# FFN weight row sums for the seven-product scheme: part of them moved to accumulating DRAM-to-DRAM DMAs, and the scheme extended to every pair from block 2 on

A Trainium2 kernel in Tile, reviewed for correctness before it was run.

## The reference

~~~python
import jax, jax.numpy as jnp
from jax import lax
import numpy as np
D_MODEL = 2048
BATCH = 1
SEQ = 256
DEPTH = 1
GLA_HEADS = 4
GLA_DK = D_MODEL // 16
GLA_DV = D_MODEL // 8
GLA_GATE_RANK = 16
GLA_GATE_TAU = 16.0
GLA_CHUNK = 64
CONV_WIDTH = 4
NSA_HEADS = 8
NSA_KV_HEADS = 2
NSA_GROUP = NSA_HEADS // NSA_KV_HEADS
NSA_HEAD_DIM = 128
CMP_BLOCK = 32
CMP_STRIDE = 16
CMP_HIDDEN = 128
SEL_BLOCK = 64
SEL_TOPK = 16
WINDOW = 512
Q_BLOCK = 128
D_FF = -(-8 * D_MODEL // (3 * 256)) * 256
EPS = 1e-6
NEG = -1e30
GLA_QK = GLA_HEADS * GLA_DK
GLA_VW = GLA_HEADS * GLA_DV
GLA_QKV = 2 * GLA_QK + GLA_VW
NSA_QW = NSA_HEADS * NSA_HEAD_DIM
NSA_KVW = NSA_KV_HEADS * NSA_HEAD_DIM
MIX_WIDTH = GLA_VW + NSA_QW
PROJ_SIZES = (GLA_QKV, GLA_GATE_RANK, GLA_VW, NSA_QW, NSA_KVW, NSA_KVW, NSA_KVW, NSA_KVW, NSA_KVW, NSA_KVW, 3 * NSA_HEADS)
PROJ_WIDTH = sum(PROJ_SIZES)
kernel_name = 'hybrid_gla_nsa_block'
def rms_norm(u, g):
    uf = u.astype(jnp.float32)
    y = uf * lax.rsqrt(jnp.mean(uf * uf, axis=-1, keepdims=True) + EPS)
    return (y * g.astype(jnp.float32)).astype(u.dtype)
def causal_short_conv(u, w):
    s = u.shape[1]
    up = jnp.pad(u, ((0, 0), (CONV_WIDTH - 1, 0), (0, 0)))
    return sum(up[:, i:i + s] * w[i] for i in range(CONV_WIDTH))
def gla_mixer(q, k, v, gate_lr, out_gate, gate_w2, gate_b, norm_g):
    b_, s, _ = q.shape
    h, c = GLA_HEADS, GLA_CHUNK
    n_chunks = s // c
    log_a = jax.nn.log_sigmoid((gate_lr @ gate_w2 + gate_b).astype(jnp.float32)) / GLA_GATE_TAU
    def chunks(u, d):
        return u.reshape(b_, n_chunks, c, h, d).transpose(1, 0, 3, 2, 4)
    qc = chunks(q.astype(jnp.float32) * GLA_DK ** -0.5, GLA_DK)
    kc = chunks(k.astype(jnp.float32), GLA_DK)
    vc = chunks(v.astype(jnp.float32), GLA_DV)
    gc = chunks(log_a, GLA_DK)
    causal = jnp.tril(jnp.ones((c, c), dtype=bool))[:, :, None]
    def step(state, inp):
        qi, ki, vi, gi = inp
        b = jnp.cumsum(gi, axis=2)
        o_inter = jnp.einsum('bhtd,bhde->bhte', qi * jnp.exp(b), state)
        decay = jnp.exp(jnp.where(causal, b[:, :, :, None, :] - b[:, :, None, :, :], -jnp.inf))
        scores = jnp.einsum('bhtd,bhsd,bhtsd->bhts', qi, ki, decay)
        o_intra = jnp.einsum('bhts,bhse->bhte', scores, vi)
        b_last = b[:, :, -1:, :]
        state = (jnp.exp(b_last[:, :, 0, :])[..., None] * state
                 + jnp.einsum('bhsd,bhse->bhde', ki * jnp.exp(b_last - b), vi))
        return state, o_inter + o_intra
    state0 = jnp.zeros((b_, h, GLA_DK, GLA_DV), jnp.float32)
    _, o = lax.scan(step, state0, (qc, kc, vc, gc))
    o = o.transpose(1, 0, 3, 2, 4).reshape(b_, s, h, GLA_DV)
    o = rms_norm(o, norm_g) * jax.nn.silu(out_gate.astype(jnp.float32)).reshape(b_, s, h, GLA_DV)
    return o.reshape(b_, s, GLA_VW).astype(q.dtype)
def nsa_mixer(q, kc_raw, vc_raw, ks_raw, vs_raw, kw_raw, vw_raw, gate_logits,
              q_g, kc_g, ks_g, kw_g, k_pos, k_w1, k_w2, v_pos, v_w1, v_w2):
    b_, s, _ = q.shape
    hk, g, dh = NSA_KV_HEADS, NSA_GROUP, NSA_HEAD_DIM
    n_cmp = (s - CMP_BLOCK) // CMP_STRIDE + 1
    n_sel_blocks = s // SEL_BLOCK
    n_sel = min(SEL_TOPK, n_sel_blocks)
    scale = dh ** -0.5
    def heads(u, n):
        return u.reshape(b_, s, n, dh).transpose(0, 2, 1, 3)
    qh = rms_norm(heads(q, NSA_HEADS), q_g).reshape(b_, hk, g, s, dh)
    cmp_idx = jnp.arange(n_cmp)[:, None] * CMP_STRIDE + jnp.arange(CMP_BLOCK)[None, :]
    def compress(u, pos, w1, w2):
        blocks = u[:, :, cmp_idx] + pos
        flat = blocks.reshape(b_, hk, n_cmp, CMP_BLOCK * dh)
        return jax.nn.silu(flat @ w1) @ w2
    k_cmp = rms_norm(compress(heads(kc_raw, hk), k_pos, k_w1, k_w2), kc_g)
    v_cmp = compress(heads(vc_raw, hk), v_pos, v_w1, v_w2)
    cmp_end = jnp.arange(n_cmp) * CMP_STRIDE + CMP_BLOCK - 1
    c_start = jnp.arange(n_cmp)[:, None] * CMP_STRIDE
    s_start = jnp.arange(n_sel_blocks)[None, :] * SEL_BLOCK
    overlap = jnp.clip(jnp.minimum(c_start + CMP_BLOCK, s_start + SEL_BLOCK)
                       - jnp.maximum(c_start, s_start), 0, None).astype(jnp.float32) / CMP_STRIDE
    k_sel = rms_norm(heads(ks_raw, hk), ks_g).reshape(b_, hk, n_sel_blocks, SEL_BLOCK, dh)
    v_sel = heads(vs_raw, hk).reshape(b_, hk, n_sel_blocks, SEL_BLOCK, dh)
    win_pad = ((0, 0), (0, 0), (WINDOW, 0), (0, 0))
    k_win = jnp.pad(rms_norm(heads(kw_raw, hk), kw_g), win_pad)
    v_win = jnp.pad(heads(vw_raw, hk), win_pad)
    gates = jax.nn.sigmoid(gate_logits.astype(jnp.float32)).reshape(b_, s, hk, g, 3).transpose(0, 2, 3, 1, 4)
    gather_blocks = jax.vmap(jax.vmap(lambda blk, ix: blk[ix]))
    sel_offsets = jnp.arange(SEL_BLOCK)
    win_offsets = jnp.arange(WINDOW + Q_BLOCK)
    sel_ids = jnp.arange(n_sel_blocks)
    def query_block(s0):
        t = s0 + jnp.arange(Q_BLOCK)
        qb = lax.dynamic_slice_in_dim(qh, s0, Q_BLOCK, axis=3)
        sc = jnp.einsum('bhgqd,bhnd->bhgqn', qb, k_cmp).astype(jnp.float32) * scale
        mc = cmp_end[None, :] <= t[:, None]
        pc = jax.nn.softmax(jnp.where(mc, sc, NEG), axis=-1) * mc
        o_cmp = jnp.einsum('bhgqn,bhnd->bhgqd', pc.astype(v_cmp.dtype), v_cmp)
        imp = jnp.einsum('bhgqn,nj->bhqj', pc, overlap)
        jt = (t // SEL_BLOCK)[:, None]
        forced = (sel_ids == 0) | (sel_ids == jt) | (sel_ids == jt - 1)
        imp = jnp.where(sel_ids > jt, -jnp.inf, jnp.where(forced, jnp.inf, imp))
        _, idx = lax.top_k(imp, n_sel)
        ks = gather_blocks(k_sel, idx).reshape(b_, hk, Q_BLOCK, n_sel * SEL_BLOCK, dh)
        vs = gather_blocks(v_sel, idx).reshape(b_, hk, Q_BLOCK, n_sel * SEL_BLOCK, dh)
        kpos = (idx[..., None] * SEL_BLOCK + sel_offsets).reshape(b_, hk, Q_BLOCK, n_sel * SEL_BLOCK)
        ms = (kpos <= t[:, None])[:, :, None]
        ss = jnp.einsum('bhgqd,bhqkd->bhgqk', qb, ks).astype(jnp.float32) * scale
        ps = jax.nn.softmax(jnp.where(ms, ss, NEG), axis=-1)
        o_sel = jnp.einsum('bhgqk,bhqkd->bhgqd', ps.astype(vs.dtype), vs)
        kwb = lax.dynamic_slice_in_dim(k_win, s0, WINDOW + Q_BLOCK, axis=2)
        vwb = lax.dynamic_slice_in_dim(v_win, s0, WINDOW + Q_BLOCK, axis=2)
        wpos = s0 - WINDOW + win_offsets
        dist = t[:, None] - wpos[None, :]
        mw = (wpos[None, :] >= 0) & (dist >= 0) & (dist < WINDOW)
        sw = jnp.einsum('bhgqd,bhkd->bhgqk', qb, kwb).astype(jnp.float32) * scale
        pw = jax.nn.softmax(jnp.where(mw, sw, NEG), axis=-1)
        o_win = jnp.einsum('bhgqk,bhkd->bhgqd', pw.astype(vwb.dtype), vwb)
        gb = lax.dynamic_slice_in_dim(gates, s0, Q_BLOCK, axis=3)
        return gb[..., 0:1] * o_cmp + gb[..., 1:2] * o_sel + gb[..., 2:3] * o_win
    n_blocks = s // Q_BLOCK
    out = lax.map(query_block, jnp.arange(n_blocks) * Q_BLOCK)
    out = out.transpose(1, 0, 4, 2, 3, 5).reshape(b_, s, NSA_QW)
    return out.astype(q.dtype)
def hybrid_layer(x, attn_norm_g, w_in, gla_conv_w, gla_gate_w2, gla_gate_b, gla_norm_g,
                 nsa_q_norm_g, nsa_kc_norm_g, nsa_ks_norm_g, nsa_kw_norm_g,
                 cmp_k_pos, cmp_k_w1, cmp_k_w2, cmp_v_pos, cmp_v_w1, cmp_v_w2,
                 w_out, ffn_norm_g, w_gate, w_up, w_down):
    n = rms_norm(x, attn_norm_g)
    proj = n @ w_in
    offsets = np.cumsum(PROJ_SIZES)[:-1].tolist()
    (g_qkv, g_lr, g_out, nq, kc, vc, ks, vs, kw, vw, ng) = jnp.split(proj, offsets, axis=-1)
    g_qkv = jax.nn.silu(causal_short_conv(g_qkv, gla_conv_w))
    gq, gk, gv = jnp.split(g_qkv, [GLA_QK, 2 * GLA_QK], axis=-1)
    gla_out = gla_mixer(gq, gk, gv, g_lr, g_out, gla_gate_w2, gla_gate_b, gla_norm_g)
    nsa_out = nsa_mixer(nq, kc, vc, ks, vs, kw, vw, ng,
                        nsa_q_norm_g, nsa_kc_norm_g, nsa_ks_norm_g, nsa_kw_norm_g,
                        cmp_k_pos, cmp_k_w1, cmp_k_w2, cmp_v_pos, cmp_v_w1, cmp_v_w2)
    h = x + jnp.concatenate([gla_out, nsa_out], axis=-1) @ w_out
    m = rms_norm(h, ffn_norm_g)
    return h + (jax.nn.silu(m @ w_gate) * (m @ w_up)) @ w_down
def setup_inputs(seed: int = 0) -> dict:
    key = jax.random.key(seed)
    ks = jax.random.split(key, 22)
    def dense(k, shape, fan_in):
        return jax.random.normal(k, shape, jnp.float32) * fan_in ** -0.5
    def gain(k, d):
        return 1.0 + 0.02 * jax.random.normal(k, (DEPTH, d), jnp.float32)
    dh = NSA_HEAD_DIM
    return {
        'x': jax.random.normal(ks[0], (BATCH, SEQ, D_MODEL), jnp.float32),
        'attn_norm_g': gain(ks[1], D_MODEL),
        'w_in': dense(ks[2], (DEPTH, D_MODEL, PROJ_WIDTH), D_MODEL),
        'gla_conv_w': dense(ks[3], (DEPTH, CONV_WIDTH, GLA_QKV), CONV_WIDTH),
        'gla_gate_w2': dense(ks[4], (DEPTH, GLA_GATE_RANK, GLA_QK), GLA_GATE_RANK),
        'gla_gate_b': 0.02 * jax.random.normal(ks[5], (DEPTH, GLA_QK), jnp.float32),
        'gla_norm_g': gain(ks[6], GLA_DV),
        'nsa_q_norm_g': gain(ks[7], dh),
        'nsa_kc_norm_g': gain(ks[8], dh),
        'nsa_ks_norm_g': gain(ks[9], dh),
        'nsa_kw_norm_g': gain(ks[10], dh),
        'cmp_k_pos': 0.1 * jax.random.normal(ks[11], (DEPTH, CMP_BLOCK, dh), jnp.float32),
        'cmp_k_w1': dense(ks[12], (DEPTH, CMP_BLOCK * dh, CMP_HIDDEN), CMP_BLOCK * dh),
        'cmp_k_w2': dense(ks[13], (DEPTH, CMP_HIDDEN, dh), CMP_HIDDEN),
        'cmp_v_pos': 0.1 * jax.random.normal(ks[14], (DEPTH, CMP_BLOCK, dh), jnp.float32),
        'cmp_v_w1': dense(ks[15], (DEPTH, CMP_BLOCK * dh, CMP_HIDDEN), CMP_BLOCK * dh),
        'cmp_v_w2': dense(ks[16], (DEPTH, CMP_HIDDEN, dh), CMP_HIDDEN),
        'w_out': dense(ks[17], (DEPTH, MIX_WIDTH, D_MODEL), MIX_WIDTH),
        'ffn_norm_g': gain(ks[18], D_MODEL),
        'w_gate': dense(ks[19], (DEPTH, D_MODEL, D_FF), D_MODEL),
        'w_up': dense(ks[20], (DEPTH, D_MODEL, D_FF), D_MODEL),
        'w_down': dense(ks[21], (DEPTH, D_FF, D_MODEL), D_FF),
    }
def reference(x, attn_norm_g, w_in, gla_conv_w, gla_gate_w2, gla_gate_b, gla_norm_g,
              nsa_q_norm_g, nsa_kc_norm_g, nsa_ks_norm_g, nsa_kw_norm_g,
              cmp_k_pos, cmp_k_w1, cmp_k_w2, cmp_v_pos, cmp_v_w1, cmp_v_w2,
              w_out, ffn_norm_g, w_gate, w_up, w_down):
    for l in range(DEPTH):
        x = hybrid_layer(x, attn_norm_g[l], w_in[l], gla_conv_w[l], gla_gate_w2[l], gla_gate_b[l],
                         gla_norm_g[l], nsa_q_norm_g[l], nsa_kc_norm_g[l], nsa_ks_norm_g[l],
                         nsa_kw_norm_g[l], cmp_k_pos[l], cmp_k_w1[l], cmp_k_w2[l], cmp_v_pos[l],
                         cmp_v_w1[l], cmp_v_w2[l], w_out[l], ffn_norm_g[l], w_gate[l], w_up[l],
                         w_down[l])
    return x
_drawn_inputs = setup_inputs
def setup_inputs(seed=0):
    import zlib
    import numpy as np
    out = dict(_drawn_inputs(seed))
    spreads = {}
    factors = {'attn_norm_g': 4.508,
     'gla_gate_w2': 4.034,
     'gla_gate_b': 187.674,
     'gla_norm_g': 6.426,
     'nsa_q_norm_g': 8.0,
     'nsa_kc_norm_g': 200.0,
     'nsa_ks_norm_g': 8.0,
     'nsa_kw_norm_g': 8.0,
     'cmp_k_pos': 8.0,
     'ffn_norm_g': 13.061,
     'cmp_v_pos': 8.0}
    for name, (base, spread) in spreads.items():
        noise = np.random.default_rng([zlib.crc32(name.encode()), seed]).standard_normal(out[name].shape)
        drawn = base * np.exp(spread * noise) if base else spread * noise
        out[name] = __import__('jax').numpy.asarray(drawn.astype(out[name].dtype))
    for name, factor in factors.items():
        out[name] = (out[name] * factor).astype(out[name].dtype)
    return out
~~~

## The kernel before

This version passed the check below.

Parts that the change does not touch are left out, as marked.

~~~python
from contextlib import ExitStack, nullcontext
import concourse.bass as bass
import concourse.tile as tile
from concourse import mybir
from concourse._compat import with_exitstack
from concourse.masks import make_identity
F32 = mybir.dt.float32
F32R = mybir.dt.float32r
BF16 = mybir.dt.bfloat16
AF = mybir.ActivationFunctionType
ALU = mybir.AluOpType
AX = mybir.AxisListType
P = 128
S = 256
NT = S // P
D = 2048
KT = D // P
DFF = 5632
FB = 512
NFB = DFF // FB
EPS = 1e-6
NEG = -1e30
ISQ = 128.0 ** -0.5
NCMP = 15
TAU = 16.0
WARM = (3, 2, 1)
LINE = 256
LEVELS = (1, 2, 4, 8, 16, 32, 64)
MASKED = LEVELS[1:]
M_UP, M_LOW = len(MASKED), len(MASKED) + 1
C_LR, C_GO, C_NQ, C_KC, C_KS, C_KW, C_NG = 2048, 2064, 3088, 4112, 4624, 5136, 5648
@with_exitstack
def kernel_body(
    ctx: ExitStack, tc: tile.TileContext, x, attn_norm_g, w_in, conv_w, gate_w2, gate_b, gla_norm_g,
    q_g, kc_g, ks_g, kw_g, k_pos, k_w1, k_w2, v_pos, v_w1, v_w2, w_out, ffn_norm_g, w_gate, w_up, w_down,
    out,
):
    nc = tc.nc
    act, mm = nc.scalar.activation, nc.tensor.matmul
    TT, TS, STT = nc.vector.tensor_tensor, nc.vector.tensor_scalar, nc.vector.scalar_tensor_tensor
    kp = ctx.enter_context(tc.tile_pool(name="kp", bufs=1))
    gp = ctx.enter_context(tc.tile_pool(name="gp", bufs=1))
    pp = ctx.enter_context(tc.tile_pool(name="pp", bufs=8, space=bass.MemoryType.PSUM))
    dp = ctx.enter_context(tc.tile_pool(name="dp", bufs=1, space=bass.MemoryType.DRAM))
    cp = tc.alloc_tile_pool(name="cp", bufs=1)
    s1p = tc.alloc_tile_pool(name="s1p", bufs=1)
    s2p = tc.alloc_tile_pool(name="s2p", bufs=1)
    wp = tc.alloc_tile_pool(name="wp", bufs=2)
    n_tiles = [0]
    def slot(pool, tag, bufs, align=None):
        def f(shape, dt=F32):
            n_tiles[0] += 1
            return pool.tile([P] + list(shape), dt, tag=tag, bufs=bufs, name=f"{tag}_{n_tiles[0]}", align_bytes=align)
        return f
    g4, g2, g1, small = slot(gp, "g4", 24, LINE), slot(s2p, "g2", 13), slot(s1p, "g1", 7), slot(s1p, "sm", 12)
    def bank():
        n_tiles[0] += 1
        return pp.tile([P, 512], F32, tag="bank", name=f"bank_{n_tiles[0]}")
    def behind(op):
        return tc.issue_after(op.ins) if op is not None else nullcontext()
    def f32(t):
        return t.bitcast(F32)
    urgent, later, background = [], [], []
    asleep = {}
    def side():
        for task in urgent:
            asleep[task] = max(asleep.get(task, 0) - 1, 0)
        for queue in (urgent, later):
            while True:
                task = next((t for t in (urgent if queue is urgent else later[:1]) if not asleep.get(t)), None)
                if task is None:
                    break
                try:
                    asleep[task] = next(task) or 0
                    return
                except StopIteration:
                    queue.remove(task)
    def drain(queue):
        while queue:
            for _ in queue.pop(0):
                pass
    def drive(mains, pace):
        credit = 0.0
        for m in mains:
            for units in m:
                count[0] += units
                if background and 0 < rate[0] <= count[0]:
                    count[0] = 0
                    if next(background[0], None) is None:
                        background.pop(0)
                credit += units
                while credit >= pace:
                    side()
                    credit -= pace
    count, rate = [0], [0]
    last = {}
    def weight(tag, nk, w, bufs, dt=F32R):
        n_tiles[0] += 1
        if tag == "raw":
            t = wp.tile([P, 4 * 536], dt, tag=tag, bufs=bufs, name=f"{tag}_{n_tiles[0]}")
            return t[:, :nk * w].rearrange("p (k w) -> p k w", w=w)
        line = LINE // 4
        t = wp.tile([P, 2, 9 * line], dt, tag=tag, bufs=bufs, name=f"{tag}_{n_tiles[0]}", align_bytes=LINE)
        return t[:, :nk, :w]
    def load(src, nk, w):
        r = weight("raw", nk, w, 3, F32)
        last["dma"] = nc.sync.dma_start(r, src)
        return r
    def split(r, nk, w, k0=0, fine=False):
        res = []
        for k in range(k0, nk, 2):
            h, o = weight("hi", 2, w, 4), weight("lo", 2, w, 4)
            for i, n in ((0, 1), (1, 1)) if fine else ((0, 2),):
                act(h[:, i:i + n], r[:, k + i:k + i + n], AF.Copy)
                last["d"] = TT(o[:, i:i + n], r[:, k + i:k + i + n], f32(h[:, i:i + n]), ALU.subtract)
            res += [(h[:, 0], o[:, 0]), (h[:, 1], o[:, 1])]
        return res
    def fetch(mat, k0, nk, c0, w):
        return load(mat[k0 * P:(k0 + nk) * P, c0:c0 + w].rearrange("(k p) w -> p k w", p=P), nk, w)
    xv = x.rearrange("(t p) d -> p t d", p=P)
    NQ = 4
    def load_x(q):
        xt = g4([NT, 512])
        nc.sync.dma_start(xt, xv[:, :, q * 512:(q + 1) * 512])
        return xt
    def small_loads():
        nc.sync.dma_start(rows[0:16, :], ffn_norm_g.rearrange("o (c p) -> (o c) p", p=P))
        for i, a in enumerate((q_g, kc_g, ks_g, kw_g)):
            nc.sync.dma_start(rows[16 + i:17 + i, :], a)
        nc.sync.dma_start(rows2[0:64, :], conv_w.rearrange("o i (c p) -> (o i c) p", p=P))
        nc.sync.dma_start(rows2[64:96, :], k_pos[0])
        nc.sync.dma_start(rows2[96:128, :], v_pos[0])
        for at in (0, 32, 64):
            nc.sync.dma_start(w2b[at:at + 16, :], gate_w2[0])
        for at in (16, 48):
            nc.sync.dma_start(w2b[at:at + 1, :], gate_b)
        nc.sync.dma_start(gng, gla_norm_g.to_broadcast([P, 256]))
        nc.sync.dma_start(cw2[:, 0, :], k_w2[0])
        nc.sync.dma_start(cw2[:, 1, :], v_w2[0])
    wi = w_in[0]
    W0 = 528
    rows0, rows, rows2 = g1([P]), g1([P]), g1([P])
    w2b, w2r = g2([512]), cp.tile([P, 512], F32R, name="w2r")
    gng = cp.tile([P, 256], F32, name="gng")
    cw2 = cp.tile([P, 2, P], F32, name="cw2")
    x_sb, first = [g4([NT, 512])], [weight("raw", 4, W0, 3, F32)]
    nc.sync.dma_start(x_sb[0][:, :, 0:256], xv[:, :, 0:256])
    nc.scalar.dma_start(rows0[0:16, :], attn_norm_g.rearrange("o (c p) -> (o c) p", p=P))
    for i in range(2):
        nc.sync.dma_start(first[0][:, i], wi[i * P:(i + 1) * P, C_LR:C_LR + W0])
    nc.sync.dma_start(x_sb[0][:, :, 256:512], xv[:, :, 256:512])
    nc.sync.dma_start(first[0][:, 2:4], wi[2 * P:4 * P, C_LR:C_LR + W0].rearrange("(k p) w -> p k w", p=P))
    x_sb.append(load_x(1))
    first.append(weight("raw", 4, W0, 3, F32))
    for c in range(2):
        last["dma"] = nc.sync.dma_start(
            first[1][:, 2 * c:2 * c + 2], wi[(4 + 2 * c) * P:(6 + 2 * c) * P, C_LR:C_LR + W0].rearrange("(k p) w -> p k w", p=P))
    x_sb += [load_x(2), load_x(3)]
# ... lines 159 to 162 left out
    def warm_up(n):
        for _ in range(n):
            mm(wb[:, :256], warm[:, 0, :], warm, start=True, stop=True)
    warm_up(WARM[0])
    ident = kp.tile([P, P], F32, name="ident")
    make_identity(nc, ident)
    mhalf = kp.tile([P, 16], F32, name="mhalf")
    nc.gpsimd.memset(mhalf, -0.5)
    def transpose(o, i, n=P):
        return nc.tensor.transpose(o, i, ident[:n, :n])
    def rsqrt_(o, i):
        nc.gpsimd.tensor_tensor(o, i, mhalf[:i.shape[0], :i.shape[1]], ALU.pow)
    done = set()
    cols = kp.tile([P, 164], F32, name="cols")
# ... lines 177 to 182 left out
    kgain = cp.tile([P, 3], F32, name="kgain")
    def third_group(to, src, low):
        act(to[:96], src[:96], AF.Copy)
        TT(to[low], src[low], f32(to[low]), ALU.subtract)
    def cols_rest():
        for _ in range(8):
            yield
        nc.gpsimd.memset(w2b, 0.0)
        with behind(last["dma"]):
            small_loads()
        for _ in range(20):
# ... lines 194 to 198 left out
        nc.vector.tensor_copy(cols[:, 16:36], pc[:, P:P + 20])
        TS(kgain, gains[:, 1:4], gains[:, 0:1], None, ALU.mult)
        third_group(w2r, w2b, slice(32, 64))
        done.add("cols")
    def flip(src, q, gcol, hi, lo, pairs=range(2), between=None):
        for pair in pairs:
            p = bank()
            for j in range(2):
# ... lines 207 to 209 left out
                yield
            for group in ((0,), (1,)) if between else ((0, 1),):
                for part in range(2):
                    for j in group:
                        k = 2 * pair + j
                        g, v = gcol[:, 4 * q + k:4 * q + k + 1], p[:, j * S:(j + 1) * S]
                        if part == 0:
                            last["a"] = act(hi[:, k, :], v, AF.Copy, scale=g)
                        else:
                            last["d"] = STT(lo[:, k, :], v, g, f32(hi[:, k, :]), ALU.mult, ALU.subtract)
                if between:
                    between(group[0])
    def squares(src, q, ss):
        for t in range(NT):
            junk = g2([512])
            act(junk, src[:, t, :], AF.Square, accum_out=ss[:, t, q:q + 1])
    def rms(out, ss):
# ... lines 227 to 229 left out
        rsqrt_(out, ms)
    def chunk(banks, xh, xl, ws, first_, end, parts=((0, 512),), t_first=False, onto=False, lead=False):
        order = [(k, t, i) for k in range(4) for t in range(NT) for i in range(3)]
        if t_first:
# ... lines 234 to 236 left out
        for k, t, i in order:
            a, m = ((xh, 0), (xh, 1), (xl, 0))[i]
            for (off, w), bk in zip(parts, banks):
                last["mm"] = mm(
                    bk[t], a[:, k, t * P:(t + 1) * P], ws[k][m][:, off:off + w],
                    start=(first_ and k == 0 and i == 0), stop=(end and k == 3 and i == 2), skip_group_check=onto)
            yield 2
    n_h, n_l = [], []
    first_rest = iter(())
    def proj(c0, evac, parts=((0, 512),), start=None):
        w = parts[-1][0] + parts[-1][1]
        banks = [[bank()[:, :pw] for _ in range(NT)] for _, pw in parts]
        ws = start(0) if start else None
        for q in range(NQ):
            if not start:
                ws = split(fetch(wi, 4 * q, 4, c0, w), 4, w)
            for i, u in enumerate(chunk(banks, n_h[q], n_l[q], ws, q == 0, q == 3, parts, lead=start and q == 0)):
                yield u
                if start and q == 0 and i == 5:
                    with behind(last["mm"]):
                        next(first_rest)
                if start and i == (14 if q == 0 else 6) and q < 3:
                    with behind(last["mm"] if q == 0 else None):
                        nxt = start(q + 1)
            if start and q < 3:
                ws = nxt
        evac(banks)
    ssx = cp.tile([P, NT, NQ], F32, name="ssx")
    rx = cp.tile([P, NT], F32, name="rx")
    rx2 = cp.tile([P, NT], F32, name="rx2")
    def first_row_tiles(hi, lo, res):
# ... lines 268 to 270 left out
        for j in range(2):
            for t in range(NT):
                last["t"] = transpose(ps[j][:, t * P:(t + 1) * P], x_sb[0][:, t, j * P:(j + 1) * P])
        with behind(last["t"]):
            warm_up(1)
        last["a"], last["d"] = None, have_cols
# ... lines 277 to 339 left out
    lmask = cp.tile([P, len(MASKED) + 2, P], F32, name="lmask")
    cneg = cp.tile([P, P], F32, name="cneg")
    mneg = cp.tile([P, NT, NCMP], F32, name="mneg")
    mone = cp.tile([P, NT, NCMP], F32, name="mone")
# ... lines 344 to 492 left out
    def gla_scores(h, res):
# ... lines 494 to 497 left out
        todo += [(e[l][:, 0, hh], e[l][:, 1, hh]) for l in LEVELS] + [(e["off"][:, 0, hh], e["off"][:, 1, hh])]
        def pick(to, m, src):
            nc.vector.copy_predicated(to, lmask[:, m, :].bitcast(mybir.dt.uint32), src)
        for at in range(0, len(todo), 4):
# ... lines 502 to 544 left out
    def gla_turn(h, y):
# ... lines 546 to 554 left out
        done.add(("out", h))
    def in_parts(hi, lo, ps, after=None):
        with behind(after):
            act(hi, ps, AF.Copy)
# ... lines 559 to 600 left out
    def ev_kv(br):
        def f(banks):
# ... lines 603 to 605 left out
            if br == 1:
                gate = st["gate"] = cp.tile([P, NT, 24], F32, name="gate")
# ... lines 608 to 646 left out
    kcm = cp.tile([P, 2 * NCMP], F32, name="kcm")
    vcm = cp.tile([P, 2, P], F32R, name="vcm")
# ... lines 649 to 654 left out
    def w1_rows(i):
# ... lines 656 to 660 left out
        return res
    def positions(w, half, new):
        blk, j0 = new([16, 2, NCMP]), 16 * half
        for h in range(2):
# ... lines 665 to 667 left out
    def compress():
        nxt, blks = [st["rows"], st["rows1"]], [st["blk"], st["blk1"]]
        for w in range(2):
# ... lines 671 to 702 left out
            if w == 0:
                mm(pk[:N2, :P], hid[:, :N2], cw2[:, 0, :], start=True, stop=True)
                ss = small([1])
                junk = g1([P])
# ... lines 707 to 710 left out
                kk = g1([P])
                TS(kk[:N2], pk[:N2, :P], rk[:N2], None, ALU.mult)
                for _ in range(25):
                    yield
                pt = bank()
                transpose(pt[:, :N2], kk[:N2, :], N2)
                TS(kcm, pt[:, :N2], kgain[:, 0:1], None, ALU.mult)
            else:
                for h in range(2):
                    mm(pk[:N3, h * P:(h + 1) * P], hid3[:, h, :N3], cw2[:, 1, :], start=True, stop=True)
                pv = pk[:, :S].rearrange("p (h d) -> p h d", h=2)
                act(vcm[:N3], pv[:N3], AF.Copy)
# ... lines 723 to 726 left out
    def ev_nq(kv):
        def f(banks):
# ... lines 729 to 735 left out
            s_ = sc[kv] = cp.tile([P, NT, 4], F32, name=f"sc{kv}")
            for t in range(NT):
                TS(s_[:, t, :], ss[:, t, :], rx2[:, t:t + 1], 1.0 / 128, ALU.mult, ALU.mult)
            TS(s_, s_, EPS, None, ALU.add)
            rsqrt_(s_.rearrange("p t h -> p (t h)"), s_.rearrange("p t h -> p (t h)"))
            for t in range(NT):
                TS(s_[:, t, :], s_[:, t, :], rx[:, t:t + 1], ISQ, ALU.mult, ALU.mult)
            urgent.append(turn_q(kv, q))
        return f
    def turn_q(kv, q):
# ... lines 746 to 753 left out
    def nsa_scores(kv, t, res):
# ... lines 755 to 757 left out
        kh, kl = (st[name][:, :, kv, :ns] for name in ("kh", "kl"))
        gv = st["gate"][:, t, 12 * kv:12 * kv + 12].rearrange("p (h b) -> p b h", b=3)
        pr = [g4([2, 2, ns]) for _ in range(2)] if t else [g4([4, 2, ns])]
        pr = [pr[j // 2][:, j % 2] if t else pr[0][:, j] for j in range(4)]
        mxs, nb, sums = small([4, 2]), small([4, 2]), small([4, 2])
        past = small([4, 2]) if t else None
        pc_ = bank()
        for j in range(4):
# ... lines 766 to 770 left out
            mm(pc_[:, j * NCMP:(j + 1) * NCMP], qf[:, j], kcm[:, kv * NCMP:(kv + 1) * NCMP],
               start=True, stop=True)
            yield
            if t:
# ... lines 775 to 780 left out
            for b in range(2):
                act(pr[j][:, b, :], sv[:, b, :], AF.Exp, bias=nb[:, j, b:b + 1], scale=scv[:, j:j + 1],
                    accum_out=sums[:, j, b:b + 1])
        c = small([4, NCMP])
        TT(c, pc_[:, :4 * NCMP].rearrange("p (h n) -> p h n", h=4), scv.unsqueeze(2).to_broadcast([P, 4, NCMP]), ALU.mult)
# ... lines 786 to 795 left out
        c3 = g2([4, P])
        nc.gpsimd.memset(c3, 0.0)
        TT(groups(c3), thrice(c), sm.unsqueeze(2).unsqueeze(3).to_broadcast([P, 4, 3, NCMP]), ALU.mult)
        rs = small([4, 2])
        nc.vector.reciprocal(rs, sums)
        TT(rs, rs, gv[:, 1:3, :].rearrange("p b h -> p h b"), ALU.mult)
        for j in range(4):
# ... lines 803 to 805 left out
    def nsa_out(kv, t, res):
        pr, c, tb = res["pr"], res["c"], slice(t * P, (t + 1) * P)
        if t == 0:
            m_h[2 + kv], m_l[2 + kv] = g4([4, S], F32R), g4([4, S], F32R)
        todo = [(b, s_) for b in range(2) for s_ in range(t + 1)] + [None]
        pts = []
        def turn(i):
            pt = bank()
            at = todo[i]
            n = P if at else N3
            parts = [g2([512], F32R) for _ in range(2 if at else 1)]
            for j in range(4):
                src = pr[j][:, at[0], at[1] * P:(at[1] + 1) * P] if at else c[:, j, :N3]
                transpose(pt[:n, j * P:(j + 1) * P], src)
                if j % 2:
                    yield
            pts.append(parts)
            if at:
                in_parts(*parts, pt)
            else:
                mid, at = parts[0], slice(G3, G3 + NCMP)
                act(mid[:N3], pt[:N3], AF.Copy)
                TT(mid[at], pt[at], f32(mid[at]), ALU.subtract)
# ... lines 829 to 833 left out
        for i, at in enumerate(todo):
            if i + 2 < len(todo):
                yield from turn(i + 2)
            if at is None:
                mm(po, vcm[:N3, kv, :], pts[i][0][:N3], start=False, stop=True)
                yield
                continue
# ... lines 841 to 845 left out
    def nsa_mix():
        tiles = [(kv, t) for kv in range(2) for t in range(NT)]
        res = {u: {} for u in tiles}
        def ready(u):
            while u[0] not in nq or not all(("key", br, t) in done for br in range(2) for t in range(NT)):
                yield
        for i, u in enumerate(tiles):
            yield from ready(u)
            yield from nsa_scores(*u, res[u])
            if i:
                yield from nsa_out(*tiles[i - 1], res[tiles[i - 1]])
        for _ in range(2):
            yield
        yield from nsa_out(*tiles[-1], res[tiles[-1]])
    h_sb = []
    hT_h, hT_l = [], []
    ssh = kp.tile([P, NT, NQ], F32, name="ssh")
    hscale, hback = kp.tile([P, NT], F32, name="hscale"), kp.tile([P, NT], F32, name="hback")
    def w_out_half(half):
        assert all(("out", h) in done for h in range(4))
        for n in range(4):
            banks = [bank() for _ in range(NT)]
            for c in range(2):
                i = 2 * half + c
                ws = split(fetch(w_out[0], 4 * i, 4, n * 512, 512), 4, 512)
                if c == half == 0:
                    h_sb.append(load_x(n))
                yield from chunk([banks], m_h[i], m_l[i], ws, c == 0, c == 1)
            for t in range(NT):
                TT(h_sb[n][:, t, :], banks[t], h_sb[n][:, t, :], ALU.add)
            if half:
                hi, lo = g4([4, S], F32R), g4([4, S], F32R)
                hT_h.append(hi)
                hT_l.append(lo)
                urgent.append(turn_h(n, hi, lo))
    PAIRS7, FIRST7 = tuple(range(8)), {0: (0, 2, 4), 1: (0, 2, 3, 4, 5)}
    EARLY7 = (0,1,2,3,4,5)
    ALL7 = 8
    FIRST7.update({f: (0, 1, 2, 3, 4, 5, 7) for f in range(2, ALL7)})
    OLD = (1, 3)
    ORDER0, ORDER = OLD + (0, 5, 2, 4, 6, 7), (0,1,2,3,4,5,6,7)
    ORDER1 = (0,1,2,6,3,4,5,7)
    forms = {}
    turned = set()
    def pair_forms(pair, v):
        f = g2([4, P])
        a0, a1, b0, b1 = v[:, 0, :P], v[:, 0, P:], v[:, 1, :P], v[:, 1, P:]
        TT(f[:, 0], b1, a1, ALU.subtract)
        TT(f[:, 1], f[:, 0], b0, ALU.subtract)
        TT(f[:, 2], b0, b1, ALU.subtract)
        TT(f[:, 3], a0, f[:, 1], ALU.add)
        r = forms[pair] = g4([2, 4, P], F32R)
        in_parts(r[:, 0], r[:, 1], f)
    def late_forms():
        for pair in PAIRS7:
            if pair not in EARLY7:
                for _ in range(6):
                    yield
                v, ks = g2([2, S]), slice(2 * pair % 4, 2 * pair % 4 + 2)
                with behind(last["d"]):
                    TT(v, f32(hT_h[pair // 2][:, ks]), f32(hT_l[pair // 2][:, ks]), ALU.add)
                    pair_forms(pair, v)
    def turn_h(n, hi, lo):
        for _ in range((7, 4, 4, 0)[n]):
            yield
        squares(h_sb[n], n, ssh)
        if n == 0:
            TS(hback, ssh[:, :, 0], 1.0 / 512, EPS, ALU.mult, ALU.add)
# ... lines 914 to 926 left out
            for j in range(2):
                k = 2 * pair + j
                g = fg[:, 4 * n + k:4 * n + k + 1]
                act(v[:, j, :], p[:, j * S:(j + 1) * S], AF.Copy, scale=g)
            ks = slice(2 * pair, 2 * pair + 2)
            in_parts(hi[:, ks, :], lo[:, ks, :], v)
            turned.update((4 * n + 2 * pair, 4 * n + 2 * pair + 1))
            if 2 * n + pair in EARLY7:
                pair_forms(2 * n + pair, v)
    SUMS = {f: (2, 5, 7) if f >= ALL7 else (7,) for f in range(2, NFB)}
    SUMS[1] = (2, 3, 4, 5)
    SUMS[0] = (4,)
    row_sums = {}
    def sum_rows(f, pair):
        n_tiles[0] += 1
        gate, up = g4([2, 512]), g4([2, 512])
        for to, m in ((gate, w_gate), (up, w_up)):
            with behind(last["dma"]):
                nc.sync.dma_start(to, m[0][2 * pair * P:(2 * pair + 2) * P, f * FB:(f + 1) * FB].rearrange("(k p) w -> p k w", p=P))
        for _ in range(3):
            yield True
        for o, i in ((up[:, 0], up[:, 1]), (up[:, 1], gate[:, 1]), (gate[:, 1], up[:, 0]), (gate[:, 0], gate[:, 1])):
            with behind(last["d"]):
                TT(o, o, i, ALU.add)
            yield True
        to = row_sums[f, pair] = [dp.tile([P, 2, 512], F32, name=f"sums{i}_{f}_{pair}") for i in range(2)]
        for part, a in zip(to, (up, gate)):
            nc.gpsimd.dma_start(part, a)
        for _ in range(1):
            yield True
    rf = kp.tile([P, NT], F32, name="rf")
    fw = {}
    def ffn_pools():
        nonlocal g2, small
        for pool in (wp, s2p, s1p, cp):
            pool.release()
        fr = ctx.enter_context(tc.tile_pool(name="fr", bufs=1, reuse_waits="tile"))
        fs = ctx.enter_context(tc.tile_pool(name="fs", bufs=1, reuse_waits="tile"))
        fp = ctx.enter_context(tc.tile_pool(name="fp", bufs=1, reuse_waits="tile"))
        fw["sum"] = slot(fs, "fsum", 2)
        fw["raw"], fw["two"] = slot(fr, "fraw", 3, LINE), slot(fp, "ftwo", 4, LINE)
        g2, small = slot(fs, "f2", 6), slot(fs, "fm", 4)
    def load4(parts):
        r, at = fw["raw"]([4, 512]) if fw else weight("raw", 4, 512, 3, F32), 0
        for mat, k0, nk, c0 in parts:
            nc.sync.dma_start(r[:, at:at + nk], mat[k0 * P:(k0 + nk) * P, c0:c0 + 512].rearrange("(k p) w -> p k w", p=P))
            at += nk
        return r
    def two_parts():
        w = fw["two"]([2, 4, 512], F32R)
        return w[:, 0], w[:, 1]
    def parts_of(src, after=None):
        if not fw:
            return split(src, 4, 512)
        n = src.shape[1]
        hi, lo = two_parts()
        in_parts(hi[:, :n], lo[:, :n], src, after)
        return [(hi[:, k], lo[:, k]) for k in range(n)]
    def parts_of2(s1, s2):
        hi, lo = two_parts()
        for i, v in enumerate((s1, s2)):
            in_parts(hi[:, 2 * i:2 * i + 2], lo[:, 2 * i:2 * i + 2], v)
        return [(hi[:, k], lo[:, k]) for k in range(4)]
    fetched = {}
    def fetch_sums(fb, pair):
        if (fb, pair) in row_sums:
            to = fetched[fb, pair] = g4([2, 512]), fw["sum"]([2, 512])
            for a, part in zip(to, row_sums[fb, pair]):
                nc.gpsimd.dma_start(a, part)
    banks = {}
    def gate_up(fb):
        def product(q, a, w, k):
            if q not in banks:
                banks[q] = bank()
            for x, m in ((a[0], w[k][0]), (a[0], w[k][1]), (a[1], w[k][0])):
                mm(banks[q], x, m, start=todo[q] == total[q], stop=todo[q] == 1)
                todo[q] -= 1
        def tokens(k, t):
            assert k in turned
            return tuple(x[k // 4][:, k % 4, t * P:(t + 1) * P] for x in (hT_h, hT_l))
        order, sevens = (ORDER0, ORDER1, ORDER)[0 if fb == 0 else 1 if fb < ALL7 else 2], FIRST7.get(fb, PAIRS7)
        last7 = max(sevens, key=order.index)
        todo = dict.fromkeys((1, 5, 6, 7), 3 * len(sevens))
        todo.update(dict.fromkeys((2, 3, 4), 3 * len(sevens) + 6 * (8 - len(sevens))))
        todo[8] = 6 * (8 - len(sevens))
        total = dict(todo)
        if fb > 1:
            urgent.append(turn_act(fb - 1, (8, 8)))
        for at, pair in enumerate(order):
            if fb > 1 and pair not in sevens:
                drain(urgent)
            if fb == 0 and at == len(OLD):
                ffn_pools()
            a, b = 2 * pair, 2 * pair + 1
            ready = row_sums.get((fb, pair))
            if at < 7:
                fetch_sums(fb, order[at + 1])
            r = load4([(w_gate[0], a, 2, fb * FB), (w_up[0], a, 1 if ready else 2, fb * FB)])
            if ready:
                s1, s2 = fetched.pop((fb, pair))
            if pair in sevens:
                w = parts_of(r[:, 0:3])
                if not ready:
                    s1, s2 = g4([2, 512]), fw["sum"]([2, 512])
                    TT(s1, r[:, 1:3], r[:, 3:4].to_broadcast([P, 2, 512]), ALU.add)
# ... lines 1032 to 1036 left out
                for q in (6, 1, 5, 7, 2, 3, 4) if at == 7 else (1, 2, 3, 5, 7, 6, 4):
                    if q in of_sums and len(of_sums) == 4:
                        ws = parts_of2(s1, s2)
                        if ready:
# ... lines 1041 to 1044 left out
                    else:
                        x, k = of_sums.pop(q)
                        product(q, x, ws, k)
                    yield 2
# ... lines 1049 to 1054 left out
            if pair == last7:
# ... lines 1056 to 1061 left out
                if fb == 1:
                    urgent.append(turn_act(0, (1, 5)))
                if fb:
                    seed(0, DOWN[min(fb - 1, 1)])
# ... lines 1066 to 1070 left out
        for t, (g, gq, u_, uq) in enumerate(((q1, 2, q5u, 3), (q7u, 4, q57u, 8))):
# ... lines 1072 to 1075 left out
            STT(g, u_, rf[:, t:t + 1], g, ALU.mult, ALU.mult)
            gs.append(g)
    hidden, acts = {}, {}
    def turn_act(fb, qs):
        for _ in range(2):
            yield
        gs = hidden.pop(fb)
        hi, lo = acts[fb] = g4([4, S], F32R), g4([4, S], F32R)
        for t in range(NT):
# ... lines 1085 to 1099 left out
    DOWN = ((6, 7), (2, 3), (6, 7), (4, 8)), ((1, 6), (7, 5), (2, 3), (4, 1))
# ... lines 1101 to 1103 left out
    def down(f):
        ah, al = acts.pop(f)
        qs = DOWN[min(f, 1)]
        for n in range(4):
            bs = [banks[q] for q in qs[n]]
            ws = parts_of(load4([(w_down[0], 4 * f, 4, n * 512)]), last["seed", 0] if n == 2 and f else None)
            if n < 3 and (f or n != 1):
                seed(n + 1, qs)
            yield from chunk([bs], ah, al, ws, False, True, onto=True)
            for t in range(NT):
                nc.scalar.copy(h_sb[n][:, t, :], bs[t])
            if n == 0 and not f:
                seed(2, qs)
    def down_last():
        f = NFB - 1
        ah, al = acts.pop(f)
        at = {q: banks[b] for q, b in ((5, 8), (7, 6), (6, 2), (2, 3), (3, 1), (1, 7), (4, 5))}
        def tokens(k, t):
            return tuple(x[:, k, t * P:(t + 1) * P] for x in (ah, al))
        def products(bk, x, w, first=False, end=False, onto=True):
            for i, (u, m) in enumerate(((x[0], w[0]), (x[0], w[1]), (x[1], w[0]))):
                mm(bk, u, m, start=(first and i == 0), stop=(end and i == 2), skip_group_check=onto)
        def plain(ws, bk, t):
            for k in range(4):
                products(bk, tokens(k, t), ws[k], end=k == 3)
                yield 2
        def put(n, t, bk):
            for c in range(0, 512, 256):
                o, v = h_sb[n][:, t, c:c + 256], bk[:, c:c + 256]
                (nc.vector.tensor_copy if c and n else nc.scalar.copy)(o, v)
                (nc.sync if c else nc.scalar).dma_start(out[t * P:(t + 1) * P, n * 512 + c:n * 512 + c + 256], o)
        def put_sum(n, t, x, y):
            o = h_sb[n][:, t, :]
            TT(o, x, y, ALU.add)
            nc.sync.dma_start(out[t * P:(t + 1) * P, n * 512:(n + 1) * 512], o)
        ws = parts_of(load4([(w_down[0], 4 * f, 4, 0)]))
        nc.scalar.copy(at[2], h_sb[1][:, 0, :])
# ... lines 1141 to 1146 left out
        for pair in range(2):
# ... lines 1148 to 1154 left out
            ws = parts_of2(s1, s2)
            fo = [tuple(forms[8 + pair][:, i, j] for i in range(2)) for j in range(4)]
            of = {1: (tokens(b, 0), w[1]), 2: (tokens(a, 0), w[0]), 3: (fo[3], w[2]), 5: (fo[0], ws[0]),
                  7: (fo[2], ws[1]), 6: (fo[1], ws[2]), 4: (tokens(a, 1), ws[3])}
            for q in (6, 1, 5, 7, 2, 3, 4) if pair else (2, 3, 5, 7, 6, 1, 4):
                onto = q in (2, 3, 4)
                products(at[q], *of[q], not pair and not onto, bool(pair), onto)
                yield 2
        ws = parts_of(load4([(w_down[0], 4 * f, 4, 1536)]))
        q1, u, q5u, q7u, q57u = (g2([512]) for _ in range(5))
        act(q1, at[1], AF.Copy)
        nc.scalar.copy(at[1][:, :384], h_sb[3][:, 1, :384])
        TT(u, at[6], q1, ALU.add)
        nc.scalar.copy(at[6][:, :P], h_sb[3][:, 1, 384:])
        TT(q5u, at[5], u, ALU.subtract)
        TT(q7u, at[7], u, ALU.add)
        TT(q57u, at[5], q7u, ALU.subtract)
        put_sum(1, 0, at[2], q1)
        put_sum(2, 0, at[3], q5u)
        put_sum(1, 1, at[4], q7u)
        put_sum(2, 1, h_sb[2][:, 1, :], q57u)
        yield from plain(ws, banks[4], 0)
        put(3, 0, banks[4])
        for bk, c, w, copy, queue in ((at[1], 0, 384, nc.vector.tensor_copy, nc.sync), (at[6], 384, P, nc.scalar.copy, nc.scalar)):
            yield from plain([tuple(m[:, c:c + w] for m in parts) for parts in ws], bk[:, :w], 1)
            o = h_sb[3][:, 1, c:c + w]
            copy(o, bk[:, :w])
            queue.dma_start(out[P:2 * P, 1536 + c:1536 + c + w], o)
    drive([proj(C_LR, ev_go(0), ((0, 256), (256, 272)), first_chunk)], 2)
    constants()
    background += [sum_rows(f, pair) for f in sorted(SUMS) for pair in SUMS[f]]
    rate[0] = 12
    drive([proj(C_GO + 512, ev_go(1)), proj(0, ev_conv(0, to_qk(qq, kk))), proj(512, ev_conv(4, to_qk(kk, qq))),
           proj(1024, ev_conv(8, to_v(0))), proj(1536, ev_conv(12, to_v(1)))], 1.5)
    later.append(gla_mix())
    rate[0] = 26
    drive([proj(C_KC, ev_kc), proj(C_KS, ev_kv(0)),
           proj(C_KW, ev_kv(1), ((0, 256), (256, 280))), proj(C_NQ, ev_nq(0))], 2.5)
    later.append(nsa_mix())
    rate[0] = 18
    drive([proj(C_NQ + 512, ev_nq(1))], 2.5)
    rate[0] = 8
    drive([w_out_half(0)], 2.4)
    drain(urgent)
    drain(later)
    drive([w_out_half(1)], 6)
    for f in range(NFB):
        if f == 1:
            later.append(late_forms())
        drive([gate_up(f)], 2 if f == 0 else 3)
        if f:
            drain(urgent)
            if f == NFB - 1:
                urgent.append(turn_act(f, (8, 8)))
            drive([down(f - 1)], 3)
    drain(urgent)
    for t, b in enumerate((7, 5)):
        nc.scalar.copy(banks[b], h_sb[0][:, t, :])
    drive([down_last()], 3)
_INS = ['x', 'attn_norm_g', 'w_in', 'gla_conv_w', 'gla_gate_w2', 'gla_gate_b', 'gla_norm_g', 'nsa_q_norm_g',
        'nsa_kc_norm_g', 'nsa_ks_norm_g', 'nsa_kw_norm_g', 'cmp_k_pos', 'cmp_k_w1', 'cmp_k_w2', 'cmp_v_pos',
        'cmp_v_w1', 'cmp_v_w2', 'w_out', 'ffn_norm_g', 'w_gate', 'w_up', 'w_down']
def kernel(**inputs):
    import numpy as _np
    import concourse.bacc as _bacc
    import concourse.tile as _tile
    from concourse import mybir as _mybir
    from concourse.bass_utils import run_bass_kernel_spmd as _run
    nc = _bacc.Bacc("TRN2", target_bir_lowering=False, num_devices=1)
    arrays, args = {}, []
    for name in _INS:
        a = _np.ascontiguousarray(inputs[name])
        if name == 'x':
            a = a.reshape(S, D)
        arrays[f"in_{name}_dram"] = a
        args.append(nc.dram_tensor(f"in_{name}_dram", a.shape, _mybir.dt.from_np(a.dtype), kind="ExternalInput").ap())
    args.append(nc.dram_tensor("out_0_dram", (S, D), _mybir.dt.float32, kind="ExternalOutput").ap())
    with _tile.TileContext(nc) as tc:
        kernel_body(tc, *args)
    r = _run(nc, [arrays], core_ids=[0])
    return r.results[0]["out_0_dram"].reshape(1, S, D)
~~~

## The change

The change lets every row pair of FFN blocks 2 and later use the seven-product form by setting `ALL7 = 2`, with pairs 2, 5 and 7 taking precomputed weight sums. Sixteen of those sums no longer pass through SBUF and the Vector engine. `add_rows` copies the weight rows into DRAM tiles and forms the four sums with accumulating GpSimd DMAs, three pairs at a time. A second pacing counter (`ticks`, `beat`) spreads these DMAs over the later projections, the output projection and the FFN blocks, and an assertion requires each block's sums to have been issued before the block starts.

~~~diff
--- before.py
+++ after.py
@@ -87,13 +87,19 @@
                 if background and 0 < rate[0] <= count[0]:
                     count[0] = 0
                     if next(background[0], None) is None:
                         background.pop(0)
+                ticks[0] += units
+                if adding and 0 < beat[0] <= ticks[0]:
+                    ticks[0] = 0
+                    if next(adding[0], None) is None:
+                        adding.pop(0)
                 credit += units
                 while credit >= pace:
                     side()
                     credit -= pace
     count, rate = [0], [0]
+    adding, ticks, beat = [], [0], [0]
     last = {}
     def weight(tag, nk, w, bufs, dt=F32R):
         n_tiles[0] += 1
         if tag == "raw":
@@ -879,9 +885,9 @@
                 hT_l.append(lo)
                 urgent.append(turn_h(n, hi, lo))
     PAIRS7, FIRST7 = tuple(range(8)), {0: (0, 2, 4), 1: (0, 2, 3, 4, 5)}
     EARLY7 = (0,1,2,3,4,5)
-    ALL7 = 8
+    ALL7 = 2
     FIRST7.update({f: (0, 1, 2, 3, 4, 5, 7) for f in range(2, ALL7)})
     OLD = (1, 3)
     ORDER0, ORDER = OLD + (0, 5, 2, 4, 6, 7), (0,1,2,3,4,5,6,7)
     ORDER1 = (0,1,2,6,3,4,5,7)
@@ -953,8 +959,35 @@
         for part, a in zip(to, (up, gate)):
             nc.gpsimd.dma_start(part, a)
         for _ in range(1):
             yield True
+    ADDED = [(f, pair) for f in range(2, 8) for pair in (2, 5)] + [(9, 7), (10, 2), (10, 5), (10, 7)]
+    def add_rows(group):
+        parts = []
+        for f, pair in group:
+            n_tiles[0] += 1
+            to = [dp.tile([P, 2, 512], F32, name=f"sums{i}_{f}_{pair}") for i in range(2)]
+            gate, up = (m[0][2 * pair * P:(2 * pair + 2) * P, f * FB:(f + 1) * FB].rearrange("(k p) w -> p k w", p=P)
+                        for m in (w_gate, w_up))
+            parts.append((to, gate, up))
+            for o, i in zip(to, (up, gate)):
+                with behind(last["dma"]):
+                    nc.sync.dma_start(o, i)
+                yield True
+                yield True
+        for half in range(2):
+            for to, gate, up in parts:
+                tc.keep_in_program_order(nc.gpsimd.dma_start(to[0][:, half], (up, gate)[half][:, 1], accum_op=ALU.add))
+                yield True
+                yield True
+        for half in (1, 0):
+            for to, _, _ in parts:
+                tc.keep_in_program_order(
+                    nc.gpsimd.dma_start(to[1][:, half], to[0][:, 0] if half else to[1][:, 1], accum_op=ALU.add))
+                for _ in range(12 // len(parts)):
+                    yield True
+        for u, (to, _, _) in zip(group, parts):
+            row_sums[u] = to
     rf = kp.tile([P, NT], F32, name="rf")
     fw = {}
     def ffn_pools():
         nonlocal g2, small
@@ -968,9 +1001,9 @@
         g2, small = slot(fs, "f2", 6), slot(fs, "fm", 4)
     def load4(parts):
         r, at = fw["raw"]([4, 512]) if fw else weight("raw", 4, 512, 3, F32), 0
         for mat, k0, nk, c0 in parts:
-            nc.sync.dma_start(r[:, at:at + nk], mat[k0 * P:(k0 + nk) * P, c0:c0 + 512].rearrange("(k p) w -> p k w", p=P))
+            last["dma"] = nc.sync.dma_start(r[:, at:at + nk], mat[k0 * P:(k0 + nk) * P, c0:c0 + 512].rearrange("(k p) w -> p k w", p=P))
             at += nk
         return r
     def two_parts():
         w = fw["two"]([2, 4, 512], F32R)
@@ -991,9 +1024,9 @@
     def fetch_sums(fb, pair):
         if (fb, pair) in row_sums:
             to = fetched[fb, pair] = g4([2, 512]), fw["sum"]([2, 512])
             for a, part in zip(to, row_sums[fb, pair]):
-                nc.gpsimd.dma_start(a, part)
+                tc.keep_in_program_order(nc.gpsimd.dma_start(a, part))
     banks = {}
     def gate_up(fb):
         def product(q, a, w, k):
             if q not in banks:
@@ -1181,14 +1214,16 @@
             copy(o, bk[:, :w])
             queue.dma_start(out[P:2 * P, 1536 + c:1536 + c + w], o)
     drive([proj(C_LR, ev_go(0), ((0, 256), (256, 272)), first_chunk)], 2)
     constants()
-    background += [sum_rows(f, pair) for f in sorted(SUMS) for pair in SUMS[f]]
+    background += [sum_rows(f, pair) for f in sorted(SUMS) for pair in SUMS[f] if (f, pair) not in ADDED]
+    adding += [add_rows(ADDED[i:i + 3]) for i in range(0, len(ADDED), 3)]
     rate[0] = 12
     drive([proj(C_GO + 512, ev_go(1)), proj(0, ev_conv(0, to_qk(qq, kk))), proj(512, ev_conv(4, to_qk(kk, qq))),
            proj(1024, ev_conv(8, to_v(0))), proj(1536, ev_conv(12, to_v(1)))], 1.5)
     later.append(gla_mix())
     rate[0] = 26
+    beat[0] = 20
     drive([proj(C_KC, ev_kc), proj(C_KS, ev_kv(0)),
            proj(C_KW, ev_kv(1), ((0, 256), (256, 280))), proj(C_NQ, ev_nq(0))], 2.5)
     later.append(nsa_mix())
     rate[0] = 18
@@ -1198,15 +1233,18 @@
     drain(urgent)
     drain(later)
     drive([w_out_half(1)], 6)
     for f in range(NFB):
+        beat[0] = 8
+        assert all((f, pair) in row_sums for pair in SUMS[f])
         if f == 1:
             later.append(late_forms())
         drive([gate_up(f)], 2 if f == 0 else 3)
         if f:
             drain(urgent)
             if f == NFB - 1:
                 urgent.append(turn_act(f, (8, 8)))
+            beat[0] = 24
             drive([down(f - 1)], 3)
     drain(urgent)
     for t, b in enumerate((7, 5)):
         nc.scalar.copy(banks[b], h_sb[0][:, t, :])
~~~

## The check

The check is the build for the chip, then a run in the instruction-level simulator with its race detector on. The run must end, and the outputs must be finite and agree with the reference within bounds. The ways it can end:

A. it passes
B. a data race: two accesses to the same memory (SBUF, PSUM or DRAM) that nothing orders, a PSUM bank conflict among them
C. a semaphore race: a wait that different increments can meet, or an increment or clear that is not ordered with a wait and can change what the wait sees
D. deadlock or hang: instructions wait on each other for ever, whether the build finds the cycle, the simulator stops, or the run times out
E. NaN or inf turns up in an output or on the way
F. wrong values: finite, but they differ from the reference by more than the check allows
G. a read of memory that was never written or still holds another tile's data, or an access out of bounds
H. the build refuses the kernel: no space, an operand or instruction that the hardware rules do not allow, or a check of the builder such as low-precision accumulation
I. the chip stops the program with an error

## The review, before the run

**Algebra of the sums.** `sum_rows` leaves `up = [u0+u1, u1+g1]` and `gate = [g0+g1+u0+u1, g1+u0+u1]`. In `add_rows`, `to` starts as `(up, gate)`.
- The first accumulate loop adds `up[:, 1]` into `to[0][:, 0]` and `gate[:, 1]` into `to[0][:, 1]`.
- The second loop, in order `(1, 0)`, adds `to[0][:, 0]` into `to[1][:, 1]`, then `to[1][:, 1]` into `to[1][:, 0]`.
- The four results and their layout are the same. Shapes are `[P, 512]` on both sides, fp32 throughout. The initial copies fill the whole tile, so nothing unwritten is read.

**Ordering on the DRAM tiles.** The Trainium skill's DMA page says an accumulate reads its destination and writes it later, so other accesses to the same bytes must be separated by a completion wait.
- Each half here gets one plain write (sync queue), exactly one accumulate (GpSimd queue), then reads.
- These are ordinary WAW and RAW pairs on tiles from `dp`, which Tile turns into semaphore waits. No two accumulates hit the same bytes.
- The accumulate whose source and destination share `to[1]` uses disjoint halves.
- `fetch_sums` reads the tiles with tracked DMAs, as before.

**The new assertion and the pacing.** A group of three takes 12+12+24 yields plus the finishing call, 49 steps. The last group of one takes 4+4+24+1 = 33. The total is 5·49+33 = 278.
- From `beat[0] = 20` to the FFN there are 768+192+384+384 = 1728 units, about 87 steps.
- A full seven-product `gate_up` gives 56 yields of 2, so 14 steps at beat 8. `down` gives 192 units, so 8 steps at beat 24.
- Estimating 15 steps each for blocks 0 and 1, the counts are about 125 before block 2 (49 needed), 147 before block 3 (98 needed) and 191 before block 5 (147 needed).
- They are about 213 before block 6 (196 needed), 279 before block 9 (245 needed), and all 278 are done before block 10.
- Some yields of blocks 0 and 1 are in unseen code. Without the non-seven pairs' yields, block 6 would still just pass.
- The remaining 16 `sum_rows` need 9 calls each, 144. About 216 are available before the FFN.

**Lookup consistency.** The assertion puts every entry in `row_sums` before the block, so `fetch_sums` and `row_sums.get` agree and `fetched.pop` finds its key. The first pair of each order (0 or 1) is never in `SUMS`.

**Forms for pairs 6 and 7.** Block 2 now needs `forms[6]`. `late_forms` is queued at block 1 and needs about a dozen side calls. `down(0)` alone gives 192/3 = 64 after `drain(urgent)`.

**Slots.** Blocks 2 to 7 now follow the pattern blocks 8 to 10 had in the passing version.
- `g4` peaks at 8 (`hT`) + 8 (forms) + 4 (`h_sb`) + 2 (acts) + 2 (sums) = 24 of 24.
- `fsum` holds the current and the next pair, 2 of 2.
- `turn_act` no longer meets the mid-block drain, but gets 112/3 = 37 side calls, as in blocks 8 to 10.
- The background `g4` order is a prefix of the old one. The DRAM tile names are unique because `ADDED` is filtered out of `background`.

**Queue order.** Marked accumulates and fetches share the GpSimd queue and are traced in program order. All edges and slot releases run forward in that order, so blocking there costs time but closes no cycle. The `last["dma"]` set in `load4` is a sync DMA, matching the sync copies behind it.

**PSUM.** With eight seven-product pairs, `todo[8]` is 0 and bank 8 serves only `turn_act`, as in old blocks 8 to 10. After `down(0)` its reuse is a tracked dependency.

**Numerics.** Pair 6 joins the seven-product form in six more blocks, and the DMA adds are fp32. The error growth should be small.

**Least trust.** The `keep_in_program_order(nc.gpsimd.dma_start(..., accum_op=ALU.add))` calls deserve the least trust. They combine a scheduling call not used before in this kernel with DRAM-to-DRAM accumulation. The skill allows accumulate from GpSimd, and HBM destinations are within its description.

Chances: A 0.76, B 0.06, C 0.02, D 0.05, E 0.01, F 0.03, G 0.01, H 0.05, I 0.01.
Forecast: A

## The result

The version passed the check. It also gave the right result on a Trainium2 chip.

## Which parts matter

Each of these was run through the same check:

- the change without its part at lines 91 to 91 (from `credit += units`) of the kernel before: was refused by the build ("AssertionError:  /   line 1266, in kernel: kernel_body(tc, *args) /   line 1233, in kernel_body: assert all((f, pair) in row_sums for pair in SUMS[f])")
- the change without its part at lines 995 to 995 (from `nc.gpsimd.dma_start(a, part)`) of the kernel before: passed the check

## Why

The sixteen moved sums hold for three reasons: each DRAM byte has a short, tracked history, the chained accumulates run in an order that gives the right numbers, and the generators finish before the blocks that read them.

**Order on the DRAM tiles.** Each half of `to[0]` and `to[1]` gets one plain copy (`nc.sync.dma_start(o, i)`), then one accumulate, then reads.
- The Trainium skill's page on DMA says an accumulate reads its destination and writes it later. It also says that only the earlier DMA's completion semaphore orders such accesses.
- Every access is traced on a tile from `dp`, so write-after-write and read-after-write become waits.
- No two accumulates hit the same half. The one that reads and writes `to[1]` uses different halves of it.
- A copy and an accumulate on raw DRAM with no wait between them could lose the add or the copy (not run).

**The numbers.** After the copies, `to[0] = (u0, u1)` and `to[1] = (g0, g1)`.
- The first accumulate loop gives `to[0] = (u0+u1, u1+g1)`.
- `for half in (1, 0)` then gives `to[1][:, 1] = g1+u0+u1`, and after that `to[1][:, 0] = g0+g1+u0+u1`. These are the four results of `sum_rows`, in its layout.
- With `(0, 1)` instead, `to[1][:, 0]` would be only `g0+g1`: finite and wrong (not run).

**Finishing in time.** `row_sums[u] = to` runs only on a generator's last call. That is call 49 for a group of three and call 33 for the last group, 278 in all.
- From `beat[0] = 20` up to the FFN there are 1728 units, about 87 calls. Block 2 needs one group, 49 calls.
- The run without the part that steps `adding` was refused at `assert all((f, pair) in row_sums for pair in SUMS[f])`. The pacing code is therefore what makes the sums exist.
- By the code, block 2 is the first that can fail in that run, since blocks 0 and 1 have no entry in `ADDED` and the stepping of `background` is unchanged. The message does not print the block.
- That assertion passes in the full version, so the calls suffice for every block. The margin is not shown.

**Why the assertion matters.** `fetch_sums` looks a pair up one pair early, while `row_sums.get((fb, pair))` looks it up again later. If a generator finished between the two, `fetched.pop` would find no key (not run). Requiring every entry before the block makes the two lookups agree.

**Reading back.** The run without the changed fetch line, so with a plain `nc.gpsimd.dma_start(a, part)`, also passed. The mark on the fetch is thus not what keeps the read correct under this check. The tracked dependency on the tile remains.

**Blocks 2 to 7.** `ALL7 = 2` gives them the pair set that blocks 8 to 10 already had: `todo[8]` becomes 0 and `SUMS` becomes `(2, 5, 7)`. The result stays within the bounds.

**Not settled.** No run removes the marks on the accumulates, so whether they are needed is open. Nor does any run measure the error added by pair 6 in six more blocks, or test other values of `beat`.

## On a chip

A simulator pass leaves open how accumulating DMAs behave on real engines, where, by the Trainium skill's page on DMA, a write that lands between the accumulate's read and its write is lost. This version also gave the right result on a Trainium2 chip, which agrees with the waits being in place there. It does not show how the timing would fall under other load.

## The review in hindsight

The forecast was right. Two steps decided it. One was the byte history, "one plain write (sync queue), exactly one accumulate (GpSimd queue), then reads". The other was the call count of 278 against the units each phase yields. The refused run confirms that the call count was the right thing to work out, because the sums exist only if the pacing code steps the generators.

There are two real but small weaknesses. The review says of the shared GpSimd queue that "All edges and slot releases run forward in that order", without walking a fetch, its slot release and an accumulate through it. The full version and the version with an unmarked fetch both passed, so the conclusion stands, but it was asserted rather than shown.

Under "Lookup consistency" it saw that the assertion makes the two lookups agree. It did not say what would happen otherwise: a sum that finishes between the lookups leaves `fetched.pop` without a key.

## What to carry to other kernels

When work moves into generators stepped by a pacing counter, count the calls up to the statement that publishes the result, and compare them with the calls made before the first reader. An assertion at the reader turns a shortfall into a build refusal, as the run without the stepping code shows. For accumulating DMAs, list the writes and reads of each byte range and check that every pair that includes a write is ordered, as the completion waits do here. Also check that chained accumulates run in the order the arithmetic needs.
